# A change to a kernel

A Trainium2 kernel in Tile. Each change is traced through the code before it is run; then its result is given, and at the end why.

## The inputs

From the reference program:

~~~python
D_MODEL = 1024
BATCH = 1
SEQ = 1024
DEPTH = 2
DEC_BATCH = 8
DEC_SEQ = 16
PAST_LEN = 128
CHUNK = 64
N_LAYERS_A = DEPTH // 2
N_LAYERS_B = DEPTH - N_LAYERS_A
HEAD_DIM = 64
N_HEADS = D_MODEL // HEAD_DIM
N_KV_HEADS = 4
GROUP = N_HEADS // N_KV_HEADS
WINDOW_A = 128
LEFT_CHUNKS_A = WINDOW_A // CHUNK
LEFT_CHUNKS_B = 8
WINDOW_B = LEFT_CHUNKS_B * CHUNK
MAX_REL = 128
N_REL = 2 * MAX_REL + 1
D_FF = 4 * D_MODEL
EPS = 1e-6
NEG = -1e30
kernel_name = "yoco_chunk_stream_encoder_step"
_drawn_inputs = setup_inputs
def setup_inputs(seed: int = 0) -> dict:
    key = jax.random.key(seed)
    ks = jax.random.split(key, 24)
    nrm = lambda k, shape, scale: jax.random.normal(k, shape, jnp.float32) * scale
    len_a = min(WINDOW_A, PAST_LEN)
    len_b = min(WINDOW_B, PAST_LEN)
    qkv_w = (N_HEADS + 2 * N_KV_HEADS) * HEAD_DIM
    return {
        "x_prompt": nrm(ks[0], (BATCH, SEQ, D_MODEL), 1.0),
        "x_sample": nrm(ks[1], (DEC_BATCH, DEC_SEQ, D_MODEL), 1.0),
        "cache_k_a": nrm(ks[2], (N_LAYERS_A, DEC_BATCH, len_a, N_KV_HEADS, HEAD_DIM), 1.0),
        "cache_v_a": nrm(ks[3], (N_LAYERS_A, DEC_BATCH, len_a, N_KV_HEADS, HEAD_DIM), 1.0),
        "cache_k_b": nrm(ks[4], (DEC_BATCH, len_b, N_KV_HEADS, HEAD_DIM), 1.0),
        "cache_v_b": nrm(ks[5], (DEC_BATCH, len_b, N_KV_HEADS, HEAD_DIM), 1.0),
        "g_attn": 1.0 + nrm(ks[6], (DEPTH, D_MODEL), 0.05),
        "g_mlp": 1.0 + nrm(ks[7], (DEPTH, D_MODEL), 0.05),
        "w_qkv_a": nrm(ks[8], (N_LAYERS_A, D_MODEL, qkv_w), D_MODEL ** -0.5),
        "g_q_a": 1.0 + nrm(ks[9], (N_LAYERS_A, HEAD_DIM), 0.05),
        "g_k_a": 1.0 + nrm(ks[10], (N_LAYERS_A, HEAD_DIM), 0.05),
        "sink_a": nrm(ks[11], (N_LAYERS_A, N_HEADS), 0.5),
        "w_o_a": nrm(ks[12], (N_LAYERS_A, N_HEADS * HEAD_DIM, D_MODEL), (N_HEADS * HEAD_DIM) ** -0.5),
        "g_kv": 1.0 + nrm(ks[13], (D_MODEL,), 0.05),
        "w_kv": nrm(ks[14], (D_MODEL, 2 * N_KV_HEADS * HEAD_DIM), D_MODEL ** -0.5),
        "g_k_b": 1.0 + nrm(ks[15], (HEAD_DIM,), 0.05),
        "w_q_b": nrm(ks[16], (N_LAYERS_B, D_MODEL, N_HEADS * HEAD_DIM), D_MODEL ** -0.5),
        "g_q_b": 1.0 + nrm(ks[17], (N_LAYERS_B, HEAD_DIM), 0.05),
        "rel_bias_b": nrm(ks[18], (N_LAYERS_B, N_HEADS, N_REL), 0.5),
        "w_o_b": nrm(ks[19], (N_LAYERS_B, N_HEADS * HEAD_DIM, D_MODEL), (N_HEADS * HEAD_DIM) ** -0.5),
        "w_up": nrm(ks[20], (DEPTH, D_MODEL, D_FF), D_MODEL ** -0.5),
        "w_down": nrm(ks[21], (DEPTH, D_FF, D_MODEL), D_FF ** -0.5),
    }
def setup_inputs(seed=0):
    import zlib
    import numpy as np
    out = dict(_drawn_inputs(seed))
    spreads = {}
    factors = {'g_q_a': 4.268, 'g_q_b': 8.0, 'sink_a': 7.199}
    for name, (base, spread) in spreads.items():
        noise = np.random.default_rng([zlib.crc32(name.encode()), seed]).standard_normal(out[name].shape)
        drawn = base * np.exp(spread * noise) if base else spread * noise
        out[name] = __import__('jax').numpy.asarray(drawn.astype(out[name].dtype))
    for name, factor in factors.items():
        out[name] = (out[name] * factor).astype(out[name].dtype)
    return out
~~~

## The kernel

This version passes the check below. Parts that the changes do not touch are left out, as marked.

~~~python
from contextlib import ExitStack, nullcontext
import numpy as np
import concourse.bass as bass
import concourse.tile as tile
from concourse import mybir
F32 = mybir.dt.float32
F32R = mybir.dt.float32r
AF = mybir.ActivationFunctionType
ALU = mybir.AluOpType
AX = mybir.AxisListType
PE = mybir.EngineType.PE
P = 128
D = 1024
KC = D // P
NT = 8
ST = NT
NTILE = NT + 1
H = 16
KV = 4
G = 4
HD = 64
FF = 4096
FB = 256
# ... lines 24 to 29 stand in the diff
NREL = 257
SLOPES = [float(np.float32(2.0) ** np.float32(-8.0 * h / H)) for h in range(1, H + 1)]
C_BA = 0
C_SA = 256
C_SL2 = 544
C_SLS = 560
C_OH = 564
C_W = 568
def shape_constants():
    c = np.zeros((P, C_W), np.float32)
    q = np.arange(P)[:, None]
    k = np.arange(2 * P)[None, :]
    ba = np.abs(q + P - k).astype(np.float32)
    ba[:64, 192:256] = BIG
    ba[64:, 0:64] = BIG
    c[:, C_BA : C_BA + 256] = ba
    sa = np.full((P, 288), BIG, np.float32)
    i = np.arange(16)
    for hh in range(4):
        for b in range(2):
            r = slice(b * 64 + hh * 16, b * 64 + hh * 16 + 16)
            sa[r, b * P : (b + 1) * P] = P + i[:, None] - np.arange(P)[None, :]
            sa[r, 256 + b * 16 : 256 + b * 16 + 16] = np.abs(i[:, None] - i[None, :])
    c[:, C_SA : C_SA + 288] = sa
    s = np.array(SLOPES, np.float32)
    c[:, C_SL2 : C_SL2 + H] = s * s / HD
    c[:, C_SLS : C_SLS + KV] = s.reshape(KV, G).T[np.arange(P) % 64 // 16]
    c[:, C_OH : C_OH + G] = np.arange(P)[:, None] % 64 // 16 == np.arange(G)
    return c
def halves(t):
    return [t[:, 0:4], t[:, 4:8]]
class Build:
    def __init__(self, tc, ins, outs):
        self.tc = tc
        self.nc = tc.nc
        self.ins = ins
        self.outs = outs
    def psum(self, role, shape, name):
        pool, tag = self.roles[role]
        return pool.tile(shape, F32, tag=tag, name=name)
    def psum_pools(self, st, name, banks, roles):
        pools = {}
        for tag, (bufs, _) in banks.items():
            pools[tag] = st.enter_context(
                self.tc.tile_pool(
                    name=f"ps_{name}_{tag}", bufs=bufs, space=bass.MemoryType.PSUM,
                    reuse_waits="tile",
                )
            )
        self.roles = {r: (pools[t], t) for r, t in roles.items()}
    def pool(self, st, name, bufs=1, side=None):
        return st.enter_context(
            self.tc.tile_pool(name=name, bufs=bufs, side=side, reuse_waits="tile")
        )
    def pad(self, st, name, n, side=None):
        self.pool(st, name, side=side).tile([P, n], F32, tag="pad", name="pad")
    def split(self, hi, lo, src, hi_eng="act", lo_eng="dve"):
        nc = self.nc
        if hi_eng == "act":
            a = nc.scalar.copy(hi, src)
        elif hi_eng == "pool":
            a = nc.gpsimd.tensor_copy(hi, src)
        else:
            a = nc.vector.tensor_copy(hi, src)
        e = nc.vector if lo_eng == "dve" else nc.gpsimd
        return a, e.tensor_tensor(lo, src, hi.bitcast(F32), ALU.subtract)
    def raw(self, shape):
        self.nraw += 1
        pool, tag = self.raws[self.nraw % len(self.raws)]
        return pool.tile(shape, F32, tag=tag, name=tag, bufs=2)
    def load_block(self, dst, w, n0, g, ks=range(0, KC, 2), first=False):
        nc = self.nc
        wr = w.rearrange("(k p) n -> p k n", p=P)
        for k0 in ks:
            raw = self.raw([P, 2, 512])
            step = 1 if first else 2
            for k in range(0, 2, step):
                self.gate = nc.sync.dma_start(
                    raw[:, k : k + step], wr[:, k0 + k : k0 + k + step, n0 : n0 + 512]
                )
# ... lines 110 to 158 left out
    def q_stage1(self, work, small, ps, t, nb, fold):
# ... lines 160 to 162 left out
        qr = work.tile([P, 8, HD], F32, tag="qr", name="qr", bufs=self.qrb)
# ... lines 164 to 178 left out
    def q_stage2(self, qpool, qr, t):
        pt = self.transpose_pairs(qr, 4)
        qT = qpool.tile([P, 2, G, P], F32R, tag="qT", name="qT", bufs=2)
# ... lines 182 to 197 left out
    def stack(self, src, even, odd):
        a, b = slice(0, 64), slice(64, 128)
# ... lines 200 to 235 left out
    def k_transpose(self, ks, dst):
        a, b = slice(0, 64), slice(64, 128)
# ... lines 238 to 261 left out
    def load_halves(self, layer, half, t, a, b, e=None):
# ... lines 263 to 269 left out
    def pv_store(self, apool, pv, dst, j):
        nc = self.nc
        t = apool.tile([P, 512], F32, tag="pvt", name="pvt", bufs=2)
# ... lines 273 to 278 left out
    def pv_out(self, apool, pv, oT, j):
        nc = self.nc
        t = apool.tile([64, 2, 2, P], F32, tag="pvt", name="pvt", bufs=1)
# ... lines 282 to 290 left out
    def score_a(self, apool, small, t, j, qT, probs):
# ... lines 292 to 297 left out
        p = apool.tile([P, G, 256], F32, tag="p", name="p", bufs=self.pb)
# ... lines 299 to 335 left out
    def score_b(self, apool, small, t, j, qT, probs):
# ... lines 337 to 350 left out
        for i2 in range(0, G, 2):
# ... lines 352 to 355 left out
            elif far:
                sf = [self.psum("s", [P, 384], "ps_sf") for _ in range(2)]
# ... lines 358 to 376 left out
            for i in range(2):
                h = i2 + i
                p = apool.tile([P, 640], F32, tag="p", name="p", bufs=self.pb)
# ... lines 380 to 388 left out
                ps.append(p)
            h2 = slice(i2, i2 + 2)
# ... lines 391 to 399 left out
    def score_w(self, apool, small, t, j, qT, probs):
# ... lines 401 to 408 left out
        for i2 in range(0, G, 2):
            sl = [self.psum("s", [P, 512], "ps_s")[:, 0:W] for _ in range(2)]
# ... lines 411 to 427 left out
            for i in range(2):
                h = i2 + i
                p = apool.tile([P, 640], F32, tag="p", name="p", bufs=self.pb)
# ... lines 431 to 434 left out
                ps.append(p)
            h2 = slice(i2, i2 + 2)
# ... lines 437 to 448 left out
    def unit(self, up, small, layer, bp, j, v8, gq8, cache_k, cache_v):
# ... lines 450 to 473 left out
        if "p" in self.engs:
            yield
            a, b = slice(0, 64), slice(64, 128)
# ... lines 477 to 512 left out
        for b in range(2):
            r = slice(b * 64, b * 64 + 64)
# ... lines 515 to 527 left out
        for b in range(2):
            c = slice(b * 64, b * 64 + 64)
# ... lines 530 to 561 left out
    def wo_phase(self, layer, sx, x8, wo):
        nc = self.nc
        with ExitStack() as st:
# ... lines 565 to 568 left out
            lo, hi = slice(0, 512), slice(512, 1024)
            def O(t, z):
# ... lines 571 to 575 left out
                else:
                    xs[t] = work.tile([P, D], F32, tag="x", name="x", bufs=3)
# ... lines 578 to 592 left out
            def M(t):
                x = xs[t]
                for n in range(2) if t not in self.wo_done else ():
                    nn = slice(n * 512, n * 512 + 512)
# ... lines 597 to 617 left out
            def T(i, src):
                c = slice(i * P, i * P + P)
                for p in (0, 1, 2, 3, 4, 5, 6):
                    turn(src[p], sx[p], c, slice(0, 4))
# ... lines 622 to 626 left out
                z += t not in self.wo_done
            for n, t in enumerate(order):
                if n + 2 < NTILE:
                    O(order[n + 2], z % 2)
                    z += order[n + 2] not in self.wo_done
                M(t)
                ready.add(t)
                for f in pend:
                    f()
                pend = []
                if t == ST:
                    def sample():
                        for h in range(2):
                            turn(xs[ST][:, h * 512 : h * 512 + 512], x8, slice(0, P), slice(4 * h, 4 * h + 4))
                    pend.append(sample)
                elif (t + 4) % NT in ready:
                    i = t % 4
                    T(i, S(i))
            for f in pend:
                f()
    def combos(self, a11, a12, a21, a22, s):
        tt = self.nc.vector.tensor_tensor
        tt(s[0], a21, a22, ALU.add)
        tt(s[1], s[0], a11, ALU.subtract)
        tt(s[3], a12, s[1], ALU.subtract)
        tt(s[2], a11, a21, ALU.subtract)
    def mm3(self, ps, ah, al, bh, bl, first, last):
        mm = self.nc.tensor.matmul
        a = mm(ps, ah, bh, start=first, stop=False, skip_group_check=True)
        mm(ps, ah, bl, start=False, stop=False, skip_group_check=True)
        return a, mm(ps, al, bh, start=False, stop=last, skip_group_check=True)
    def behind(self, a, b):
        self.tc.add_manual_dep(b.ins, a.ins.name, AFTER, reason="order")
    def follow(self, a, b):
        if self.pe is not None:
            self.behind(self.pe, a)
        self.pe = b
    def up_pools(self, st, layer):
        sx = [None] * 8
        for p in (6, 2, 3, 5, 7, 4, 1, 0):
            pool = self.pool(st, f"h{p}_{layer}", side="right")
            shape = [P, KC, P] if p == 7 else [P, 4, NT // 2 * P]
            sx[p] = [pool.tile(shape, F32R, tag=f"sx{v}", name="sx") for v in range(2)]
        qp = self.pool(st, f"uq{layer}", side="right")
        rp = self.pool(st, f"ur{layer}", side="right")
        return sx[:7], sx[7], (qp, rp)
    def up_raw(self, layer, pools, b):
        rp = pools[1]
        wu = self.ins["w_up"][layer].rearrange("(h k p) n -> h p k n", h=2, p=P)
        raw = []
        for h in range(2):
            r = rp.tile([P, 4, FB], F32, tag="r", name="ru", bufs=3)
            self.nc.sync.dma_start(r, wu[h, :, :, b * FB : (b + 1) * FB])
            raw.append(r)
        return raw
    def up_first(self, layer, pools):
        tt = self.nc.gpsimd.tensor_tensor
        raw = self.up_raw(layer, pools, 0)
        q = [pools[0].tile([P, 4, FB], F32R, tag=f"q{v}", name="wq") for v in range(2)]
        self.split(q[0], q[1], raw[0], "act", "pool")
        both = pools[1].tile([P, 4, FB], F32, tag="r", name="rt", bufs=3)
        b11, b12 = raw[0][:, :, 0:P], raw[0][:, :, P:FB]
        b21, b22 = raw[1][:, :, 0:P], raw[1][:, :, P:FB]
        t = b11, both[:, :, 0:P], b12, both[:, :, P:FB]
        tt(t[0], b12, b11, ALU.subtract)
        tt(t[1], b22, t[0], ALU.subtract)
        tt(t[3], b21, t[1], ALU.subtract)
        tt(t[2], b22, b12, ALU.subtract)
        return raw, q, t
    def mlp_up(self, layer, sx, x8, rp, first):
        nc = self.nc
        tt = nc.vector.tensor_tensor
        with ExitStack() as st:
            self.psum_pools(
                st, f"up{layer}", dict(x=(2, 1), z=(2, 1), y=(2, 1), s=(1, 1), t=(1, 1)),
                dict(x="x", y="y", z="z", s="s", t="t"),
            )
            groups = [[f"t0{n}" for n in (1, 2, 0, 3)] + ["q00", "q01"], ["t11", "t12"], ["t10", "t13"], ["q10", "q11"]]
            home = {}
            for n, tags in enumerate(groups):
                wp = self.pool(st, f"uw{n}_{layer}")
                home.update((t, wp) for t in tags)
            hp = self.pool(st, f"uh{layer}")
            def weights(b):
                raw, q0, t0 = first if b == 0 else (self.up_raw(layer, rp, b), None, None)
                lo = "dve" if b else "pool"
                quad = []
                for h in range(2):
                    if h == 0 and b == 0:
                        quad.append(q0)
                        continue
                    q = [
                        take(f"q{b % 2}{v}") if h else rp[0].tile([P, 4, FB], F32R, tag=f"q{v}", name="wq")
                        for v in range(2)
                    ]
                    self.split(q[0], q[1], raw[h], lo_eng=lo)
                    quad.append(q)
                b11, b12 = raw[0][:, :, 0:P], raw[0][:, :, P:FB]
                b21, b22 = raw[1][:, :, 0:P], raw[1][:, :, P:FB]
                t = b11, b22, b12, b21
                if b:
                    tt(t[0], b12, b11, ALU.subtract)
                    tt(t[2], b22, b12, ALU.subtract)
                    tt(t[1], b22, t[0], ALU.subtract)
                    tt(t[3], b21, t[1], ALU.subtract)
                else:
                    t = t0
                ts = [None] * 4
                for n in (1, 2, 0, 3):
                    w = take(f"t{b % 2}{n}")
                    self.split(w[:, 0], w[:, 1], t[n], lo_eng=lo)
                    ts[n] = w[:, 0], w[:, 1]
                q = lambda h, n: [quad[h][v][:, :, n * P : n * P + P] for v in range(2)]
                return quad, [q(0, 0), q(1, 0), q(1, 1), ts[3], ts[0], ts[1], ts[2]]
            def act(t, src):
                a = nc.scalar.activation(t, src, AF.Relu)
                nc.scalar.activation(t, t, AF.Square)
                return a
            def sample(quad):
                s8 = self.psum("s", [P, FB], "ps_s8")
                z = []
                for h in range(2):
                    for k in range(4):
                        kk = h * 4 + k
                        z.append(self.mm3(
                            s8, x8[0][:, kk], x8[1][:, kk], quad[h][0][:, k], quad[h][1][:, k],
                            kk == 0, kk == KC - 1,
                        ))
                self.follow(z[0][0], z[-1][1])
                h8 = hp.tile([P, FB], F32, tag="h8", name="h8")
                self.marks = [act(h8, s8)]
                return h8
            def turn(b, h8):
                t8 = self.psum("t", [P, 2, P], "ps_t8")
                for h in range(2):
                    nc.tensor.transpose(t8[:, h], h8[:, h * P : h * P + P], self.ident)
                h8t = hp.tile([P, 2, 2, P], F32R, tag="h8t", name="h8t")
                self.split(h8t[:, 0], h8t[:, 1], t8)
                nc.gpsimd.dma_start(self.h8d[b], h8t.bitcast(F32))
            def tokens(blk, quad, ws, e, c, with_sample):
                w = c.stop - c.start
                v = [z[:, c] for z in e]
                def product(ps, p, first, last):
                    (wh, wl), (sh, sl) = ws[p], sx[SIDE[p]]
                    z = [
                        self.mm3(
                            ps, wh[:, k], wl[:, k], sh[:, k, c], sl[:, k, c],
                            first and k == 0, last and k == 3,
                        )
                        for k in range(4)
                    ]
                    self.follow(z[0][0], z[-1][1])
                X = self.psum("x", [P, 512], "ps_x")[:, 0:w]
                Y = self.psum("y", [P, 512], "ps_y")[:, 0:w]
                Z = self.psum("z", [P, 512], "ps_z")[:, 0:w]
                product(X, 0, True, True)
                nc.scalar.copy(v[0], X)
                product(Z, 1, True, True)
                tt(v[0], Z, v[0], ALU.add)
                act(v[0], v[0])
                product(X, 5, False, True)
                nc.scalar.copy(v[1], X)
                if with_sample:
                    h8 = sample(quad)
                product(X, 6, False, True)
                a = nc.scalar.copy(v[3], X)
                product(Y, 4, True, True)
                b = tt(v[3], Y, v[3], ALU.add)
                if with_sample:
                    self.marks += [a, b]
                act(v[3], v[3])
                product(X, 3, False, True)
                act(v[2], X)
                if with_sample:
                    turn(blk, h8)
                product(Y, 2, False, True)
                tt(v[1], Y, v[1], ALU.add)
                act(v[1], v[1])
            def wtile(tag):
                return home[tag].tile([P, 4, FB] if tag[0] == "q" else [P, 2, 4, P], F32R, tag=tag, name="w")
# ... lines 807 to 824 stand in the diff
        wd = self.ins["w_down"][layer].rearrange("(b h p) n -> h p b n", h=2, p=P)
        with ExitStack() as st:
            self.psum_pools(st, f"dn{layer}", dict(y=(4, 1), x=(4, 1)), dict(x="x", y="y"))
            kinds = dict(
                s=([P, 2, 4, 512], F32R), w=([P, 2, 4, 512], F32R), h=([P, 4, 2, 2, P], F32R),
                r=([P, 4, 512], F32), p=([P, 4, D], F32),
            )
            homes = {}
            def fresh(tag):
                shape, dt = kinds[tag[0]]
                return homes[tag].tile(shape, dt, tag=tag, name=tag)
            slots = {}
            def place(name, *tags, side=None):
                pool = self.pool(st, f"d{name}{layer}", side=side)
                for t in tags:
                    homes[t] = pool
                    slots[t] = fresh(t)
            def take(tag):
                return slots.pop(tag) if tag in slots else fresh(tag)
            for n, tags in enumerate((("p0",), ("w2",), ("s2",), ("r5", "r6"), ("h8",), ("s1",), ("w1",), ("s0",))):
                place(f"e{n}_", *tags, side="right")
            place("a", "w0", "r1")
            place("b", "r2")
            place("c", "r3")
            place("d", "r4")
            xp = self.pool(st, f"dx{layer}")
            xs = {}
            for t in range(NT // 2, NT):
                xs[t] = xp.tile([P, D], F32, tag=f"x{t}", name="x")
            self.bias_tiles(xp)
            xp.tile([P, 504], F32, tag="pad", name="pad")
            place("g", "r0")
            yp = self.pool(st, f"dy{layer}")
            for t in (ST, 0, 1):
                xs[t] = yp.tile([P, D], F32, tag=f"x{t}", name="x")
            yp = self.pool(st, f"dz{layer}")
            for t in (2, 3):
                xs[t] = yp.tile([P, D], F32, tag=f"x{t}", name="x")
            self.pe = self.sp = None
            self.nr = 0
            def take_raw():
                self.nr += 1
                return take(f"r{RORDER[(self.nr - 1) % 7]}")
            N = [slice(0, 512), slice(512, 1024)]
            ns = NFB // 4
            count = 0
            for s in range(ns):
                b = [[None, None], [None, None]]
                svs = {}
                def load(dst, src):
                    a = nc.sync.dma_start(dst, src)
                    if s == 0:
                        if self.sp is not None:
                            self.behind(self.sp, a)
                        self.sp = a
                def load_b(h, n):
                    r = take_raw()
                    load(r, wd[h, :, s * 4 : s * 4 + 4, N[n]])
                    b[h][n] = r
                def load_s(p):
                    nonlocal count
                    z = take(f"s{count % 3}")
                    svs[p] = z, f"w{(count + (count >= 9) + (count >= 16)) % 3}"
                    count += 1
                    load(z[:, 1].bitcast(F32), self.hd[s][:, p])
                def wsplit(p, src):
                    w = take(svs[p][1])
                    self.cut = self.split(w[:, 0], w[:, 1], src)
                    return w[:, 0], w[:, 1]
                def ssplit(p):
                    z = svs[p][0]
                    self.cut = self.split(z[:, 0], z[:, 1], z[:, 1].bitcast(F32))
                    return z[:, 0], z[:, 1]
                def load_x(*ts):
                    for t in ts if s == 0 else ():
                        load(xs[t], self.xd[t])
                if layer == 0 and s == 1:
                    self.prep_bias(self.dp)
                def load_h():
                    h8 = take("h8")
# ... lines 905 to 924 left out
                def product(banks, w, sv, first, done):
                    for i in range(4):
                        c = slice(i * P, i * P + P)
# ... lines 928 to 951 left out
                X = [bank("x") for _ in range(4)]
# ... lines 953 to 969 left out
                Z = [bank("y") for _ in range(4)]
# ... lines 971 to 984 left out
                Y = [bank("y") for _ in range(4)]
# ... lines 986 to 1017 left out
    def prep_bias(self, dp):
        nc = self.nc
        with ExitStack() as st:
# ... lines 1021 to 1031 left out
            def fsrc(h, off, n, nh, hs, w):
                return bass.AP(
                    tensor=ra.tensor, offset=ra.offset + h * P * 384 + 127 + off,
                    ap=[[383, n], [hs * P * 384, nh], [1, w]],
# ... lines 1036 to 1038 left out
            for h4 in range(G):
                for b in range(2):
                    r = slice(b * 64 + h4 * 16, b * 64 + h4 * 16 + 16)
# ... lines 1042 to 1046 left out
    def load_gains(self, pool):
        nc, I = self.nc, self.ins
        g = pool.tile([5 * KC, P], F32, tag="pvt", name="g", bufs=1)
# ... lines 1050 to 1068 left out
    def run(self):
        nc, tc = self.nc, self.tc
        I = self.ins
# ... lines 1072 to 1078 left out
        with ExitStack() as top:
            cp = self.pool(top, "const")
            self.pad(top, "edge", 104, "right")
            dp = top.enter_context(tc.tile_pool(name="dram", bufs=1, space=bass.MemoryType.DRAM))
# ... lines 1083 to 1099 left out
            self.oTd = [
                [
                    [dram([P, 2 if t < NT and CFG[l]["o2"] else 1, 4, P], f"oTd{l}_{b}_{t}")
# ... lines 1103 to 1109 left out
            self.hd = [dram([P, 7, 4, 512], f"hd{n}") for n in range(NFB // 4)]
            self.h8d = [dram([P, 2, 2, P], f"h8d{n}") for n in range(NFB)]
            self.qT8d = [[dram([P, 512], f"qT8d{l}_{j}") for j in range(KV)] for l in range(2)]
# ... lines 1113 to 1122 left out
            for layer in range(2):
                with ExitStack() as st:
# ... lines 1125 to 1135 left out
                    with ExitStack() as more:
                        self.wa.append(self.pool(more, f"wb{layer}"))
                        wo = self.attention(layer)
                    sx, x8, rp = self.up_pools(st, layer)
                    first = self.up_first(layer, rp)
                    self.wo_phase(layer, sx, x8, wo)
                    low.close()
                    self.mlp_up(layer, sx, x8, rp, first)
                self.mlp_down(layer, y if layer else lambda t: self.xd[t])
    def sinks(self, ring):
        nc, I = self.nc, self.ins
# ... lines 1147 to 1161 left out
    def attention(self, layer):
        nc, I = self.nc, self.ins
# ... lines 1164 to 1179 left out
        with ExitStack() as st:
# ... lines 1181 to 1192 left out
            self.scratch = lambda s, d, n: work.tile(s, d, tag="scr", name=n, bufs=2)
# ... lines 1194 to 1206 left out
            def X(t):
                if A and t == ST:
                    xr[t] = apool.tile([P, D], F32, tag="qT", name="x", bufs=2)
                elif A:
                    xr[t] = work.tile([P, D], F32, tag="x", name="x", bufs=2)
                elif t == ST:
                    nb = cfg["bias_bufs"]
                    x = ring.tile([P, G, 256], F32, tag="biasB", name="x", bufs=nb)
# ... lines 1215 to 1218 left out
            def N(t, at="h"):
# ... lines 1220 to 1224 left out
                elif at == "p" and A:
                    hh = apool.tile([P, 2, 4, P], F32R, tag="p", name="hh", bufs=cfg["p_bufs"])
                    hl = apool.tile([P, 2, 4, P], F32R, tag="p", name="hl", bufs=cfg["p_bufs"])
                    hh, hl = ([z[:, 0], z[:, 1]] for z in (hh, hl))
                elif at == "pt":
                    hh = [apool.tile([P, 4, P], F32R, tag="pth", name="hh") for _ in range(2)]
                    hl = [apool.tile([P, 4, P], F32R, tag="ptl", name="hl") for _ in range(2)]
                else:
                    n = cfg["p_bufs"]
                    hh = [apool.tile([P, 4, P], F32R, tag="p", name="hh", bufs=n) for _ in range(2)]
                    hl = [apool.tile([P, 4, P], F32R, tag="p", name="hl", bufs=n) for _ in range(2)]
# ... lines 1236 to 1241 left out
            def spill(t):
                for z in range(2):
                    c = slice(4 * z, 4 * z + 4)
# ... lines 1245 to 1255 left out
            def chunks(t, w, done, role):
                ps = []
                def chunk(k):
                    if k == 0:
                        ps.append(self.psum(role, [P, 512], "ps_mm"))
# ... lines 1261 to 1277 left out
            def Q1(t, nb, role="m"):
                def done(ps):
                    qss[t] = self.q_stage1(work, small, ps, t, nb, A)
                return chunks(t, lambda: wq[nb], done, role)
# ... lines 1282 to 1317 left out
            def V(g, fills=()):
# ... lines 1319 to 1327 left out
                for i, (get, *r) in enumerate(l):
                    if not cfg["sf"]:
                        pend.append((self.p_split(apool, get), *r))
                    for _ in range(-(-ns * i // n), -(-ns * (i + 1) // n)):
                        next(scores, None)
                    if cfg["sf"]:
                        pend.append((self.p_split(apool, get), *r))
# ... lines 1335 to 1350 left out
            def WO(t, half):
# ... lines 1352 to 1357 left out
                elif kind == 1:
                    oh = work.tile([P, 4, P], F32R, tag="qr", name="oh", bufs=self.qrb)
                    ol = work.tile([P, 4, P], F32R, tag="qr", name="ol", bufs=self.qrb)
# ... lines 1361 to 1365 left out
                if home == "x":
                    xt = work.tile([P, D], F32, tag="x", name="xo", bufs=2)
# ... lines 1368 to 1375 left out
                def chunk(i):
# ... lines 1377 to 1380 left out
                    nn = slice(n * 512, n * 512 + 512)
# ... lines 1382 to 1387 left out
            def bias_b(j):
                b = ring.tile([P, G, 256], F32, tag="biasB", name="biasB", bufs=cfg["bias_bufs"])
# ... lines 1390 to 1396 left out
            wq = {}
# ... lines 1398 to 1437 left out
            if 1 not in psp:
                wq[0] = self.wslot()
                self.load_block(wq[0], wq_src, 0, gq)
# ... lines 1441 to 1457 left out
            if 1 in psp:
                wq[0] = self.wslot()
                for k0 in range(0, KC, 2):
                    self.load_split(wq[0], 1, [k0, k0 + 1])
# ... lines 1462 to 1479 left out
            for _ in range(cfg["la"] - 2):
# ... lines 1481 to 1509 left out
            def load(n, i):
                if n == 0:
                    if i == 0:
                        wq[1] = self.wslot()
                    if 2 not in psp:
                        self.load_block(wq[1], wq_src, 512, gq, [2 * i])
                    else:
                        self.load_split(wq[1], 2, [2 * i, 2 * i + 1])
# ... lines 1518 to 1565 left out
            for _ in u_prev:
# ... lines 1567 to 1631 left out
def kernel(**inputs):
# ... lines 1633 to 1645 left out
    for i, (shape, dtype) in enumerate(_OUTS):
        dt = mybir.dt.from_np(np.dtype(dtype))
        outs.append(nc.dram_tensor(f"out_{i}", shape, dt, kind="ExternalOutput").ap())
# ... lines 1649 to 1652 left out
~~~

## The check

Each version is built for the chip and then run in the instruction-level simulator with its race detector on. The run must end, and the outputs must be finite and agree with the reference within bounds. A version can fail by a data race, a semaphore race, a deadlock, NaN or inf, wrong values, a read of memory that it has not written, or a refusal by the build. The simulator fills memory that was never written with NaN and refuses most reads of bytes that still belong to an earlier tile. Tile gives a tile its slot at its first write; tiles of one tag take their slots in the order in which the code first writes them, while other ready work may be reordered; a deadlock over slots is found when the kernel is built.

## Change 1, to the kernel above

~~~diff
--- before.py
+++ after.py
@@ -24,6 +24,7 @@
 NFB = FF // FB
 SIDE = (0, 1, 6, 2, 3, 4, 5)
 HB = 11
+EARLY_BLOCKS = 2
 RORDER = (0, 1, 5, 2, 3, 6, 4)
 EPS = 1e-6
 BIG = 1e30
@@ -807,18 +808,28 @@
             new = {t: wtile(t) for tags in groups for t in tags}
             take = lambda tag: new.pop(tag) if tag in new else wtile(tag)
             self.pe = None
-            for b in range(NFB):
-                quad, ws = weights(b)
-                e = [hp.tile([P, 512], F32, tag="h", name="hc", bufs=HB) for _ in range(4)]
-                if b == 0:
-                    tokens(b, quad, ws, e, slice(0, 256), False)
-                    tokens(b, quad, ws, e, slice(256, 512), True)
-                else:
-                    tokens(b, quad, ws, e, slice(0, 512), True)
-                s = [hp.tile([P, 512], F32, tag="h", name="hs", bufs=HB) for _ in range(3)]
+            halves = [slice(0, 256), slice(256, 512)]
+            def htile(name):
+                return hp.tile([P, 512], F32, tag="h", name=name, bufs=HB)
+            def finish(b, e):
+                s = [htile("hs") for _ in range(3)]
                 self.combos(*e, [s[0], s[1], e[2], s[2]])
                 for p, z in enumerate((e[0], e[1], e[3], s[0], s[1], e[2], s[2])):
                     nc.gpsimd.dma_start(self.hd[b // 4][:, p, b % 4], z)
+            begun = []
+            for b in range(EARLY_BLOCKS):
+                quad, ws = weights(b)
+                e = [htile("hc") for _ in range(4)]
+                tokens(b, quad, ws, e, halves[0], False)
+                begun.append((b, quad, ws, e))
+            for b, quad, ws, e in begun:
+                tokens(b, quad, ws, e, halves[1], True)
+                finish(b, e)
+            for b in range(EARLY_BLOCKS, NFB):
+                quad, ws = weights(b)
+                e = [htile("hc") for _ in range(4)]
+                tokens(b, quad, ws, e, slice(0, 512), True)
+                finish(b, e)
     def mlp_down(self, layer, out):
         nc = self.nc
         tt = nc.vector.tensor_tensor
~~~

### Trace

1. The diff, hunk by hunk.
 - `EARLY_BLOCKS = 2`: a new module constant.
 - `halves`, `htile`: two 256-column slices, and a helper giving `hp` tiles with tag "h", `bufs=HB` = 11, [128, 512] F32.
 - `finish(b, e)`: three "h" tiles, `combos`, and seven DMAs to `self.hd[b // 4][:, p, b % 4]`.
 - First loop, b = 0, 1: `weights(b)`, four "h" tiles, `tokens` on columns 0:256 without sample.
 - Second loop, same b: `tokens` on 256:512 with sample, then `finish`.
 - Third loop, b = 2..15: full-width `tokens`, then `finish`.
 - Buffers touched through reordering: rp[0] tags `q0`, `q1`; rp[1] tag `r`; tags `q00`, `q01`, `q10`, `q11`; tags `t00`..`t13`; PSUM tags x, y, z, s, t; the chain `self.pe`.

2. PE order after the change. `follow` does `self.behind(self.pe, a)` and then sets `self.pe = b`. Here `a` is the first matmul of a product or sample and `b` is its last. `behind` calls `add_manual_dep(b.ins, a.ins.name, AFTER, ...)`, and the callers pass the earlier group first. The printed use `self.follow(z[0][0], z[-1][1])` in every `product` makes one chain in code order. `self.pe = None` precedes the loops. The chain is now: block 0 on 0:256 (products 0, 1, 5, 6, 4, 3, 2), block 1 on 0:256 (same), block 0 on 256:512 with its sample, block 1 on 256:512 with its sample, then blocks 2 to 15. The definition of `AFTER` is not printed. Whether the result hangs on it is examined in step 7.

3. The "h" ring. The first loop takes 4 + 4 = 8 slots. `finish(0)` takes 3, making 11 = HB. `finish(1)` takes 3 more, which need three slots of block 0's tiles. Their last readers are `combos` and the hd DMAs of block 0, all issued earlier and dependent on nothing of `finish(1)`. Block 2's four tiles follow the same way, behind the rest of block 0's tiles. Does any e tile of block 1 wait on a later one? No: tiles one to eleven all have fresh slots. This ring holds.

4. The raw ring, tag `r`, `bufs=3`. `up_first` takes ru, ru and rt, filling all three. `weights(1)` calls `up_raw`, two new tiles, which need the slots of block 0's raw[0] and raw[1]. Their readers are `self.split(q[0], q[1], raw[0], ...)`, the `tt` calls in `up_first`, and in `weights(0)` the split of raw[1] and two of the four splits of `t0`. None of these lies in `tokens`. They can finish before block 0's second half. The ring holds.

5. The double-buffered weights. `take(f"q{b % 2}{v}")` gives `q00`/`q01` for b = 0 and `q10`/`q11` for b = 1; `take(f"t{b % 2}{n}")` gives t00..t03 and then t10..t13. With exactly two blocks in flight these tags are disjoint. Block 2 reuses the b = 0 tags only in the third loop, after both second halves in code order. No trouble here.

6. The remaining weight tiles are quad[0]. For b = 0, `quad.append(q0)` uses the tiles made in `up_first`: `pools[0].tile([P, 4, FB], F32R, tag=f"q{v}", name="wq")`. For b = 1, h = 0 takes the other branch: `rp[0].tile([P, 4, FB], F32R, tag=f"q{v}", name="wq")`. `rp` is `(qp, rp)` from `up_pools`, so `rp[0]` is the same pool `uq{layer}` and the tags are the same `q0`, `q1`. The pool comes from `self.pool(st, f"uq{layer}", side="right")` with the default `bufs=1`, and neither tile call passes bufs. There is one slot per tag, with no `b % 2`.
 Who still reads block 0's quad[0] when `weights(1)` writes it? `ws[0]` is `q(0, 0)`, which is `quad[0][v][:, :, 0:128]`, read by `product(X, 0, True, True)` in `tokens(0, ..., halves[1], True)`. `sample(quad)` reads `quad[0][0][:, k]` and `quad[0][1][:, k]` for k = 0..3 there too. Both are now in the second loop, after `weights(1)`. The old loop finished both halves of block 0 before `weights(1)`.

7. The cycle with real blocks. The new `q0` tile's first write is the scalar copy in `self.split(q[0], q[1], raw[0], lo_eng="dve")` of `weights(1)`. It needs the single slot of `q0`, which is released only when every reader of block 0's tile is done, including `tokens(0, 256:512)`. `tokens(1, 0:256)` begins with `product(X, 0, ...)`, which reads block 1's quad[0] and so waits for that write. By step 2, the first product of `tokens(0, 256:512)` is chained behind the last product of `tokens(1, 0:256)`. The loop closes: write of the new `q0` → release of the old `q0` → block 0 second half on PE → block 1 first half on PE → write of the new `q0`.
 Could the scheduler escape by running block 0's second half early? The `follow` edges forbid it. Were `AFTER` weaker than an ordering edge, the PSUM rings would still press the same way. Tag x has 2 slots, y 2 and z 2, taken in code order, and block 1's first-half tiles X, Y and Z come before block 0's second-half ones. Block 0's first half takes slot 1 of each and block 1's first half takes slot 2. Block 0's second half then needs slot 1, already free. PSUM alone would therefore not close the cycle; the `follow` chain is what does.

8. Could this show as wrong data instead of a hang? Tile tracks releases per tile and makes the new tile wait for all accessors of the old one. The old tile's later reads count among them, so the slot is not overwritten early. A race or a stale read does not come first. A cycle over slots is found when the kernel is built.

9. The other new accesses, briefly. `tokens` on a half writes `v = [z[:, c] for z in e]`, and `finish` runs after both halves, so each e tile is fully written before `combos`. PSUM slices `[:, 0:256]` stay in one 2 KiB bank. `self.h8d[blk]` is written once per block through `turn(blk, h8)`. `h8` and `h8t` have one slot each in `hp`, but their first writes and last reads for block 0 both precede block 1's in code order. Space is unchanged, since no tag or bufs grew.

10. Weighing. The "h", `r` and double-buffered weight rings hold. The single-slot `q0`/`q1` ring does not: block 1's tile is needed by PE work ordered ahead of the last readers of block 0's tile. It does not depend on data or timing, and arises in layer 0 at the first entry to `mlp_up`. The forecast is a deadlock over slots, reported when the kernel is built.

Verdict before the run: it deadlocks (chance of passing: 3 in 100).

### Result

The version deadlocked.

~~~text
DeadlockException: Deadlock detected!
Tile r0_9571 (needed by I-9572, InstDMACopy from kernel.py::886) is waiting for a slot of tag 'r0' (without tag= or offset=, a tile's tag is its name) of pool 'dg0' (bufs=1); all of that tag's slots are held by r0_9025.
Tile wq_5964 (needed by I-5966, InstTensorCopy from kernel.py::90) is waiting for a slot of tag 'q0' of pool 'uq0' (bufs=1); all of that tag's slots are held by wq_5257.
Tile ru_6389 (needed by I-6390, InstDMACopy from kernel.py::680) is waiting for a slot of tag 'r' of pool 'ur0' (bufs=3); all of that tag's slots are held by ru_5960, ru_5962, ru_6387.
If the tiles on a line above must be live at the same time, raise bufs= for their tag or give some of them another tag.
  line 1660, in kernel: with tile.TileContext(nc, **TC_KW) as tc:
~~~

## Trying a fix

Steps 6 and 7 found it: `wq_5964`, block 1's `quad[0]`, wants the one slot of `q0` in `uq0`, held by `wq_5257`. The `ru_6389` and `r0_9571` lines likely follow. Block 1 needs other storage; its spent `r` slots supply it without growing a pool.

~~~diff
--- before.py
+++ after.py
@@ -712,7 +712,8 @@
                 raw, q0, t0 = first if b == 0 else (self.up_raw(layer, rp, b), None, None)
                 lo = "dve" if b else "pool"
+                keep = 0 < b < EARLY_BLOCKS
                 quad = []
                 for h in range(2):
-                    if h == 0 and b == 0:
+                    if h == 0 and (b == 0 or keep):
                         quad.append(q0)
                         continue
@@ -725,5 +726,6 @@
                 b11, b12 = raw[0][:, :, 0:P], raw[0][:, :, P:FB]
                 b21, b22 = raw[1][:, :, 0:P], raw[1][:, :, P:FB]
-                t = b11, b22, b12, b21
+                both = rp[1].tile([P, 4, FB], F32, tag="r", name="rt", bufs=3) if keep else raw[0]
+                t = both[:, :, 0:P], b22, both[:, :, P:FB], b21
                 if b:
                     tt(t[0], b12, b11, ALU.subtract)
@@ -738,4 +740,9 @@
                     self.split(w[:, 0], w[:, 1], t[n], lo_eng=lo)
                     ts[n] = w[:, 0], w[:, 1]
+                if keep:
+                    qh = rp[1].tile([P, 4, FB], F32R, tag="r", name="wq", bufs=3)
+                    ql = raw[0].bitcast(F32R)
+                    self.split(qh, ql, raw[0])
+                    quad[0] = [qh, ql]
                 q = lambda h, n: [quad[h][v][:, :, n * P : n * P + P] for v in range(2)]
                 return quad, [q(0, 0), q(1, 0), q(1, 1), ts[3], ts[0], ts[1], ts[2]]
~~~

Block 1 keeps `raw[0]` whole by putting two combinations in the third `r` slot. Its high part then takes the slot of a spent tile, and its low part replaces `raw[0]` in place, as `ssplit` does. No write waits for block 0's second half, and no pool grows. Block 2's second load waits for block 1's second half, which needs nothing from it. The remaining risks are the F32R view of an F32 tile and a hidden second slot cycle. Chance of passing: 86 in 100.

The patched version was refused by the build.

~~~text
DOES NOT COMPILE: [INTERNAL_ERROR] [NCC_INLA001] Unhandled exception with message: === BIR verification failed ===
Reason: Instruction output is consumed by FP32r matmult I-5991 but is not rounded to FP32r
Instruction: I-5961
Opcode: DMACopy
Instruction Source: (DMACopy: I-5961)Source Kernel "kernel:"File "kernel.py",line 680
Output index: 0
Argument AP:
Access Pattern: [[1024,128],[256,4],[1,256]]
Offset: 0
Memory Location: {ru_5960}@SB<0,93760>(128x4096)#Internal DebugInfo: <ru_5960||[128, 4, 256]>
[cut]
~~~

### A second try, on top of the first

No deadlock is reported any more, so the slot cause stands; the first patch fell short in its own storage. The message, cut at its end, says that FP32r matmult I-5991 consumes the output of DMACopy I-5961, which writes `ru_5960` without rounding. That location is block 1's `raw[0]`: `up_raw` loads it as F32, and `ql = raw[0].bitcast(F32R)` hands the same location to the matmuls as low weights. The later rounded write in place does not satisfy the build. A repair can give the low part a tile of its own that only rounded outputs write, still without growing a pool. By then the splits have spent both `raw[1]` and `both`, so two of the three `r` slots come free while `raw[0]` is still the source. The high and low tiles can take them.

~~~diff
--- before.py
+++ after.py
@@ -742,5 +742,5 @@
                 if keep:
                     qh = rp[1].tile([P, 4, FB], F32R, tag="r", name="wq", bufs=3)
-                    ql = raw[0].bitcast(F32R)
+                    ql = rp[1].tile([P, 4, FB], F32R, tag="r", name="wq", bufs=3)
                     self.split(qh, ql, raw[0])
                     quad[0] = [qh, ql]
~~~

Both new tiles are written only by `split`, as F32R, so no F32 DMA names their locations. Their slots come from `raw[1]` and `both`, whose readers do not need `quad[0]`; `raw[0]` leaves once split. Block 2 then gets one `r` slot at once and the other after block 1's second half, which waits on neither. Space is unchanged. A refusal or ring cycle hidden so far is the remaining risk. Chance of passing: 88 in 100.

The patched version passed the check.

The run confirms the diagnosis: with low and high weights in tiles of their own, no deadlock and no refusal is left; the patched version was not run on a chip. The patch cures the fault and keeps the change's order. It gives up early loading of block 2's second raw tile, which waits for block 1's second half, and splits block 1's `quad[0]` last. A second slot for `q0` and `q1` would cost 8 KiB per partition.

## Why change 1 failed

The deciding rule is in the code and the message: a pool with `bufs=1` frees a tag's slot only after the last reader of its tile, and here those readers are ordered behind the next tile's first use. In the older kernel both halves of block 0 were traced before `weights(1)`, which protected the slot. The first try's refusal adds a caution: the build may refuse an FP32r matmul that reads a location which a DMA wrote unrounded, even if a later write in place rounds it. It does not refuse every such case: `load_s` loads `z[:, 1].bitcast(F32)` by DMA and `ssplit` rounds it in place, and that passes. There the tile itself is F32R, while `raw[0]` is an F32 tile viewed as F32R; the runs do not show which difference the build tests, so a tile of its own is a repair that works and not shown to be the only one.

On a chip. The build stops while the instructions are being ordered, so no program exists and nothing reaches a chip.

The trace in hindsight. The forecast was right, and by the real cause. Step 6 decided it, with step 7 tracing the loop.

Step 7 is false in "PSUM alone would therefore not close the cycle". Tiles of one tag are first written in code order, so block 0's second-half X tile must be written after block 1's first-half X tile, whose first product needs the new `q0`. The free slot does not help, and the `follow` chain is a second closure, not the sole one. The same step had first said, rightly, that the rings "would still press the same way", and its end contradicts that.

The open doubt about `AFTER` therefore did not matter. The counts of 11 `h` slots and 3 `r` slots hold, and in the patched version the same 3 `r` slots also carry block 1's `quad[0]`.

To carry over. When a loop is reordered so that two blocks' weights live together, check every tile of both blocks, including those made in a helper before the loop, for a tag with fewer slots than the tiles that must now live together. The order deadlocks where the last readers of the tile that holds the slot must come after work that needs the waiting tile.
